# A change to a kernel

A Trainium2 kernel in raw Bass. Each change is traced through the code before it is run; then its result is given, and at the end why.

## The inputs

From the reference program:

~~~python
D_MODEL = 1024
BATCH = 1
SEQ = 256
DEPTH = 1
GRID_W = 64
CTX_LEN = 256
HEAD_DIM = 64
A_HEADS = 4
R_HEADS = 4
R_DK = 64
R_DV = 128
A_QK = A_HEADS * 2 * HEAD_DIM
A_V = A_HEADS * 2 * HEAD_DIM
R_QK = R_HEADS * R_DK
R_V = R_HEADS * R_DV
D_IN = 2 * A_QK + A_V + 2 * R_QK + 2 * R_V
D_MIX = A_V + R_V
Q_BLOCK = 128
RET_CHUNK = 128
ROPE_BASE = 10000.0
N_EXPERTS = 64
N_GROUPS = 8
TOPK_GROUPS = 4
TOP_K = 8
D_EXPERT = D_MODEL // 4
D_SHARED = D_MODEL // 4
ROUTED_SCALE = 2.5
MOE_BLOCK = 128
NORM_EPS = 1e-6
DEPTH_2 = 2
CHUNK = 64
N_EVEN = (DEPTH_2 + 1) // 2
N_ODD = DEPTH_2 // 2
DEEPNORM_ALPHA = (2.0 * DEPTH_2) ** 0.25
DEEPNORM_BETA = (8.0 * DEPTH_2) ** -0.25
D_FF = 2816
N_SUB = 3
LN_EPS = 1e-5
RMS_EPS = 1e-6
NEG_INF = -1e30
A_HEADS_2 = 8
A_HEAD_DIM = 64
A_WIDTH = A_HEADS_2 * A_HEAD_DIM
IDX_HEADS = 8
IDX_DIM = 64
TOPK_MAX = 256
SPARSE_Q_BLOCK = 32
B_HEADS = 4
B_HEAD_DIM = 128
B_WIDTH = B_HEADS * B_HEAD_DIM
CONV_K = 4
EVEN_IN = sum(EVEN_SIZES)
C_HEADS = 16
def setup_inputs(seed=0):
    out = dict(first_inputs(seed))
    for name, value in second_inputs(seed + 1).items():
        if name != "x":
            out[name + "_2"] = value
    return out
def setup_inputs(seed=0):
    import zlib
    import numpy as np
    out = dict(_drawn_inputs(seed))
    spreads = {}
    factors = {'lambda_k1': 8.0,
     'lambda_q2': 8.0,
     'mod_b_2': 3.779,
     'gdn_a_log_2': 8.0,
     'gdn_dt_bias_2': 2.959,
     'gdn_norm_g_2': 8.0,
     'mla_q_norm_g_2': 8.0,
     'mla_kv_norm_g_2': 8.0}
    for name, (base, spread) in spreads.items():
        noise = np.random.default_rng([zlib.crc32(name.encode()), seed]).standard_normal(out[name].shape)
        drawn = base * np.exp(spread * noise) if base else spread * noise
        out[name] = __import__('jax').numpy.asarray(drawn.astype(out[name].dtype))
    for name, factor in factors.items():
        out[name] = (out[name] * factor).astype(out[name].dtype)
    return out
~~~

## The kernel

This version passes the check below. Parts that the changes do not touch are left out, as marked.

~~~python
import math
from contextlib import ExitStack
import numpy as np
import concourse.bass as bass
from concourse import mybir
P = 128
D = 1024
KT = D // P
T = 256
TT = T // P
HALF = 256
N_EXP = 64
D_EXP = 256
D_FF = 2816
SLOTS = 6
SLOT = KT * HALF
# ... lines 17 to 27 left out
LN_EPS = 1e-5
# ... lines 29 to 34 stand in the diff
N_OVER = 16
# ... lines 36 to 75 left out
    axis, half, f = d // 32, (d % 32) // 16, d % 16
# ... lines 77 to 88 left out
    for kt in range(2):
# ... lines 90 to 92 left out
    for kt in range(2):
# ... lines 94 to 116 left out
    tok = np.arange(T)
    before = np.concatenate([(kt * P + p)[:, None] < tok[None, :] for kt in range(2)], axis=1).astype(np.float32)
# ... lines 119 to 125 left out
def build(nc, A, out, h2_rows, moe_rows):
# ... lines 127 to 132 left out
    with ctx:
        sems = {}
        def S(name):
            if name not in sems:
                sems[name] = ctx.enter_context(nc.semaphore(name))
            return sems[name]
        def sb(name, shape, dt=F32):
# ... lines 140 to 142 left out
        WR = BIG[:, 2:8]
        ARENA = BIG[:, 8:17].rearrange("p a n -> p (a n)")
        XS = sb("x_streams", [P, 2, KT, T])
        H = sb("h", [P, 2, KT, T])
        SQ = sb("squares", [P, KT, T])
        HID = sb("hidden", [P, 2, 2, T])
        SIL = sb("silu_gate", [P, 2, 2, T])
        GW = sb("expert_weight", [P, 2, T])
        RR = sb("rinv", [P, 2 * T])
        MEAN = sb("mean", [P, T])
        K0 = sb("always", [P, 896])
        COLS = sb("param_cols", [P, 392])
        MODC = sb("mod_cols", [P, 2, 72])
# ... lines 156 to 166 left out
        PS = ctx.enter_context(nc.psum_tensor("ps", [P, 8, 512], F32))
        IDN, ONES = K0[:, 0:128], K0[:, 128:256]
        COS, SIN, SWP = K0[:, 256:512], K0[:, 512:768], K0[:, 768:896]
        AXS = XS[:, 0]
        X = XS[:, 1]
        MIX = H[:, 1]
        U_IN = H[:, 0]
        def ar(off, *shape):
            n = int(np.prod(shape))
            v = ARENA[:, off:off + n]
            if len(shape) == 2:
                v = v.rearrange("p (a b) -> p a b", a=shape[0])
            if len(shape) == 3:
                v = v.rearrange("p (a b c) -> p a b c", a=shape[0], b=shape[1])
            return v
        def col(name, i=0, n=1):
            a = PARAMS[name][0] + i
            return COLS[:, a:a + n]
        def small(at, n=1):
# ... lines 186 to 189 left out
        uses = {}
        def take(name, bank, full=None, free=None):
# ... lines 192 to 209 left out
        def plan(name, bank, full=None, free=None):
            return settle(take(name, bank, full, free))
        loads = []
        released = []
        def load(view, width, rel):
            loads.append((view, width))
            released.append(rel)
# ... lines 217 to 284 left out
        BASE_AT = [i for i in range(N_PAIRS) if PAIRS[i] < N_BASE]
# ... lines 286 to 302 left out
            return (f"back_in{4 * tt + k // 2}", 16)
# ... lines 304 to 334 stand in the diff
            plan_units(tag, FFN_UNITS, A["ffn_gate"][2 * l + s], A["ffn_up"][2 * l + s], A["ffn_down"][2 * l + s])
# ... lines 336 to 339 left out
        mod_at = {}
        def plan_mod(key):
            mod_at[key] = (len(mod_at) % 2, len(mod_at) // 2)
        for a in range(ADA_LATE):
# ... lines 344 to 351 stand in the diff
        plan_ffn("ffn0", 0, 0)
# ... lines 353 to 356 left out
        for n, kind in enumerate(hyb_slots):
            turn = hyb_turn[n]
# ... lines 359 to 436 left out
        def wait(eng, pair):
            eng.wait_ge(S(pair[0]), pair[1])
        def slot_view(L, width, kt=KT):
            return WR[:, L % SLOTS, 0:kt * width].rearrange("p (k n) -> p k n", k=kt)
# ... lines 441 to 468 left out
        OVER_UP = [BIG[:, 1 + 2 * e:3 + 2 * e, :].rearrange("p a n -> p (a n)") for e in range(2)]
        OVER_DOWN = [BIG[:, 5 + e, :] for e in range(2)]
        SH_UP = BIG[:, 2:4, :].rearrange("p a n -> p (a n)").rearrange("p (k g n) -> p k g n", k=KT, g=2)
        SH_DOWN = BIG[:, 4, :].rearrange("p (k n) -> p k n", k=2)
        C_ROW = AACC[:, :, :].rearrange("p a n -> p (a n)")
        C2_EARLY = SIL[:, :, :, :].rearrange("p a b t -> p (a b t)")
# ... lines 475 to 490 left out
        SCORE = ar(4912, 2, T)
        WORK = ar(5424, T)
# ... lines 493 to 501 left out
        KCH = ar(15984, 9, P)
        IKW = ar(17136, KT, 144)
# ... lines 504 to 517 left out
        QT, KTT = ar(2560, 16, T), ar(6656, 16, T)
# ... lines 519 to 524 left out
        KRAW = ar(17536, T)
# ... lines 526 to 531 stand in the diff
        OV_OFF = AXS[:, 6, 192:256]
        HSEL = GW[:, :, :].rearrange("p a t -> p (a t)").rearrange("p (h n) -> p h n", h=4)
# ... lines 534 to 560 left out
        g1c = small(216, 8)
# ... lines 562 to 564 left out
        y_of = lambda kt: PS[:, 4 + kt // 2, (kt % 2) * T:(kt % 2 + 1) * T]
# ... lines 566 to 568 left out
        block = ctx.enter_context(nc.Block())
        @block.sync
        def _(sp):
# ... lines 572 to 579 left out
            def fetch_all(L0, n):
                for L in range(L0, L0 + n):
                    fetch(L)
# ... lines 583 to 615 left out
            first_units = ph["ffn0"].L0
# ... lines 617 to 624 left out
            back = moe_rows.rearrange("(t p k) n -> t p k n", t=2, p=P)
# ... lines 626 to 641 stand in the diff
            sp.wait_ge(S("out_stored"), 16 * 4)
        @block.tensor
        def _(pe):
            mm = nc.tensor.matmul
            def weights(L):
                pe.wait_ge(S(f"weights_in{L % SLOTS}"), 16 * (L // SLOTS + 1))
            def open_bank(name):
                u = uses[name]
                if u.prev is not None:
                    wait(pe, u.prev.free)
                return PS[:, u.bank]
            def full(ins, name):
                ins.then_inc(S(uses[name].full[0]), 1)
# ... lines 655 to 683 left out
            for j in range(12):
                L = L_PROJ + j // 2
# ... lines 686 to 794 left out
            def shift(tag, ytag):
                wait(pe, uses[f"{ytag}0"].free)
                b = open_bank(f"{tag}_shift")
                for kt in range(2):
                    last = mm(b[:, 0:T], ONES, AXS[:, kt, :], start=kt == 0, stop=kt == 1)
                full(last, f"{tag}_shift")
            def project_out(tag, k, norm=None, halves=((0, KT),), between=None, first=None):
                for a, z in halves:
                    wait(pe, ("mix_ready", k) if z == KT else first)
                    for n in range(4):
                        L = out_loads[tag] + n
# ... lines 806 to 826 left out
            def feature_sum(name, src, ready, k):
                pe.wait_ge(S(ready), k)
                b = open_bank(name)
                for kt in range(KT):
                    last = mm(b[:, 0:T], ONES, src[:, kt, :], start=kt == 0, stop=kt == KT - 1)
# ... lines 832 to 838 stand in the diff
                    last = mm(b[:, tt * N_EXP:(tt + 1) * N_EXP], U_IN[:, kt, tt * P:(tt + 1) * P], RW[:, kt, :],
                              start=kt == 0, stop=kt == KT - 1)
            full(last, "router")
            for n in range(4):
                b = open_bank(f"h2t{n}")
                tt, half = n // 2, n % 2
# ... lines 845 to 932 left out
            def down(i):
                bs = [open_bank(f"my{i}{y}") for y in "ab"]
                wait(pe, uses[f"mh{i}"].free)
                if i in OVER_AT:
                    pe.wait_ge(S("over_down"), 32 * (OVER_AT.index(i) + 1))
                    ws = OVER_DOWN
                else:
                    part = (BASE_AT.index(i), "down")
                    wait(pe, cell_in(CELL[part]))
                    ws = [cell(*part)[:, e, :] for e in range(2)]
                w = [x.rearrange("p (m n) -> p m n", m=2) for x in ws]
                ht = HID[:, i % 2, 1, :].rearrange("p (m n) -> p m n", m=2)
                for y in range(2):
                    for m in range(2):
                        for e in range(2):
                            last = mm(bs[y][64 * e:64 * e + 64, :], ht[:, m, 64 * e:64 * e + 64],
                                      w[e][:, m, y * 512:(y + 1) * 512], start=m == 0, stop=m == 1)
                    full(last, f"my{i}{'ab'[y]}")
# ... lines 951 to 975 left out
            for kt in range(KT):
                last = nc.tensor.transpose(y_of(kt)[:, 0:P], ROWS[:, 0, 0, kt * P:(kt + 1) * P], IDN)
# ... lines 978 to 996 stand in the diff
                        for L, u in parts:
                            w = slot_view(L, HALF)
                            for m in range(2):
                                ins = mm(PS[:, u.bank, m * T:(m + 1) * T], w[:, kt, m * P:(m + 1) * P], U_IN[:, kt, :],
                                         start=kt == 0 and m == 0, stop=kt == KT - 1 and m == 1)
# ... lines 1002 to 1044 stand in the diff
                for n, bank in enumerate((b, c)):
# ... lines 1046 to 1050 left out
                wait(pe, uses[f"{ytag}3"].free)
# ... lines 1052 to 1056 left out
            def u_ready(phase, kt):
                for n, (a, _) in enumerate(GROUPS):
                    if kt == a:
                        pe.wait_ge(S("u_ready"), 4 * phase + n + 1)
# ... lines 1061 to 1067 stand in the diff
                full(last, "hy_ik")
# ... lines 1069 to 1083 left out
            def pair_up(names, L0, phase):
                banks = [open_bank(x) for x in names]
# ... lines 1086 to 1098 left out
            for n, kind in enumerate(hyb_slots):
# ... lines 1100 to 1103 left out
                L = L_HYB + n
# ... lines 1105 to 1107 left out
                for m in range(2):
                    for kt in range(KT):
# ... lines 1110 to 1112 left out
                        else:
                            last = mm(b[:, m * T:(m + 1) * T], w[:, kt, m * P:(m + 1) * P], U_IN[:, kt, :],
# ... lines 1115 to 1122 stand in the diff
                mm(b[0:4, tt * P:(tt + 1) * P], s_g[:, 4 * tt:4 * tt + 4], incl_, start=True, stop=True)
# ... lines 1124 to 1134 left out
            def attention(tag, heads, score, value, probs, att, beside=None):
                k0 = {"dsa": 0, "mla": 8}[tag]
# ... lines 1137 to 1314 left out
            for n in range(2):
                L = L_KVUP + n
# ... lines 1317 to 1346 left out
        def _(act):
# ... lines 1348 to 1350 left out
            def full(name):
                wait(act, uses[name].full)
                return PS[:, uses[name].bank]
            def freed(ins, name):
                ins.then_inc(S(uses[name].free[0]), 1)
            act.dma_start(COLS[:, :], A["cols"]).then_inc(S("cols_in"), 16)
            act.wait_ge(S("cols_in"), 16)
            c0 = PARAMS["c"][0]
            go(CS[:, :, :], COLS[:, c0:c0 + 24].rearrange("p (j k) -> p j k", j=3), ACT.Silu).then_inc(S("silu_c"), 1)
# ... lines 1360 to 1365 left out
            for n in range(4):
                b = full(f"ada_row{n}")
# ... lines 1368 to 1374 stand in the diff
            act.wait_ge(S("c_row_in"), 16)
            go(C_ROW, C_ROW, ACT.Silu).then_inc(S("c_row"), 1)
# ... lines 1377 to 1381 left out
            for j in range(12):
                b = full(f"pj{j}")
                wide = not (j < 4 or j in (8, 9))
                if wide:
                    dst = DK[:, j - 4, 0:T] if j < 8 else RK[:, j - 10, 0:T]
                    go(dst, b[:, 0:T], ACT.Copy)
                if j >= 2:
# ... lines 1389 to 1395 stand in the diff
                freed(go(RG[:, 2 * n:2 * n + 2, :], b.rearrange("p (a n) -> p a n", a=2), ACT.Silu), f"rg{n}")
            def value_copy(n):
                b = full(f"vt{n}")
                dst = (DV if n < 4 else RV)[:, 2 * (n % 2):2 * (n % 2) + 2, ((n // 2) % 2) * HALF:((n // 2) % 2 + 1) * HALF]
# ... lines 1400 to 1416 left out
            def decay_exps(h):
                if h:
# ... lines 1419 to 1425 stand in the diff
            for u in range(8):
# ... lines 1427 to 1434 left out
            go(C_ROW, C2_EARLY, ACT.Copy).then_inc(S("c_row"), 1)
# ... lines 1436 to 1486 left out
            y_copy(N_PAIRS - 1)
# ... lines 1488 to 1498 stand in the diff
            def layer_norm(k, tag, ytag):
                act.wait_ge(S("centered"), 2 * k - 1)
                go(SQ[:, 0:4, :], AXS[:, 0:4, :], ACT.Square).then_inc(S("squared_part"), 1)
                wait(act, uses[f"{ytag}2"].free)
                go(SQ[:, 4:6, :], AXS[:, 4:6, :], ACT.Square).then_inc(S("squared_part"), 1)
                act.wait_ge(S("centered"), 2 * k)
                go(SQ[:, 6, :], AXS[:, 6, :], ACT.Square).then_inc(S("squared_part"), 1)
                wait(act, uses[f"{ytag}3"].free)
                go(SQ[:, 7, :], AXS[:, 7, :], ACT.Square).then_inc(S("squared_part"), 1)
                wait(act, uses[f"{tag}_sq"].free)
                go(RR[:, 0:T], RR[:, 0:T], ACT.Sqrt, bias=n_eps).then_inc(S("std_ready"), 1)
# ... lines 1510 to 1643 left out
        def _(pool):
            def spread(dst, src, name):
                pool.dma_start(dst, src.to_broadcast([P] + list(src.shape[1:]))).then_inc(S(name), 16)
            pool.dma_start(SM[:, 0:80], A["spread_small"]).then_inc(S("spread_in"), 16)
            pool.dma_start(BC[:, 0:256], A["spread_lambda"]).then_inc(S("spread_in"), 16)
            pool.dma_start(POSC[:, :], A["position_cols"]).then_inc(S("spread_in"), 16)
# ... lines 1650 to 1652 left out
            def mod_load(key, src):
                slot, k = mod_at[key]
                if k:
                    pool.wait_ge(S(f"mod_used{slot}"), k)
                pool.dma_start(MR[:, slot, :], src).then_inc(S(f"mod_in{slot}"), 16)
            for a in range(ADA_LATE):
                mod_load(("ada", a), A["ada_late"][a])
                if a == 1:
# ... lines 1661 to 1667 stand in the diff
# ... lines 1668 to 1677 left out
            def overflow(k, kind):
                dst, w = (OVER_UP, A["exp_up"]) if kind == "up" else (OVER_DOWN, A["exp_down"])
# ... lines 1680 to 1700 left out
            def ffn_mods(tag):
                l, j0, n = FFN_MODS[tag]
                for a in range(n):
                    mod_load((tag, a), A["mod_w"][l, j0 + a])
# ... lines 1705 to 1711 left out
            for i in range(N_PAIRS):
# ... lines 1713 to 1718 left out
                if i:
# ... lines 1720 to 1733 stand in the diff
            V = nc.vector
            chain = [0]
            def link(ins):
                chain[0] += 1
                ins.then_inc(S("vector_chain"), 1)
                dve.wait_ge(S("vector_chain"), chain[0])
            def tell(ins, name, n):
                ins.then_inc(S(name), 1)
                dve.wait_ge(S(name), n)
            def full(name):
                wait(dve, uses[name].full)
                return PS[:, uses[name].bank]
# ... lines 1746 to 1749 left out
            def tt_(out_, a, b, op):
                return V.tensor_tensor(out_, a, b, op)
# ... lines 1752 to 1755 left out
            def stt(out_, a, s1, b, op0, op1):
                return V.scalar_tensor_tensor(out=out_, in0=a, scalar=s1, in1=b, op0=op0, op1=op1)
# ... lines 1758 to 1813 left out
            def mod_item(key, row, *outs):
                slot, k = mod_at[key]
                dve.wait_ge(S(f"mod_in{slot}"), 16 * (k + 1))
                w = MR[:, slot, :].rearrange("p (h n) -> p h n", h=2)
                for h, dst in enumerate(outs):
                    ins = V.scalar_tensor_tensor(out=w[:, h], in0=w[:, h], scalar=1.0, in1=row, op0=M, op1=M, accum_out=dst)
                ins.then_inc(S(f"mod_used{slot}"), 1)
# ... lines 1821 to 1880 left out
            def ret_weigh(h):
# ... lines 1882 to 1884 left out
                flat = SD[:, h % 2].rearrange("p k t -> p (k t)")
# ... lines 1886 to 1894 left out
# ... lines 1895 to 1901 stand in the diff
# ... lines 1902 to 1969 left out
# ... lines 1970 to 1976 stand in the diff
# ... lines 1977 to 2096 left out
            for i in range(N_PAIRS):
# ... lines 2098 to 2108 left out
                if i:
# ... lines 2110 to 2136 stand in the diff
                    link(tt_(ROWS[:, 0, 0, :], ROWS[:, 0, 0, :], ROWS[:, 0, 1, :], AD))
# ... lines 2138 to 2144 left out
            def columns(k, gain, bias):
# ... lines 2146 to 2152 left out
                else:
# ... lines 2154 to 2159 stand in the diff
                    if bias:
                        link(tt_(AXS[:, a:z], AXS[:, a:z], over(RR[:, T:2 * T], z - a), AD))
# ... lines 2162 to 2167 stand in the diff
                    else:
# ... lines 2169 to 2172 left out
            def layer_norm(k, tag, ytag):
# ... lines 2174 to 2190 stand in the diff
                for n, src in enumerate((AXS, SQ)):
# ... lines 2192 to 2328 left out
            for n in range(2):
# ... lines 2330 to 2335 left out
                if n:
                    tell(ins, "dec_arg", 1)
# ... lines 2338 to 2344 stand in the diff
            link(tt_(QG, QKV[:, 0:4, :].rearrange("p h (t n) -> p (h t) n", t=2), EGR, M))
# ... lines 2346 to 2460 left out
def by_rows(w, cols):
    k = w.shape[0] // P
    return w[:, cols].reshape(k, P, len(cols)).transpose(1, 0, 2).reshape(P, -1)
def tiles(w, width, starts=None):
    starts = range(0, w.shape[1], width) if starts is None else starts
    return np.stack([by_rows(w, np.arange(c, c + width)) for c in starts])
def dot_tiles(w):
    return w.reshape(w.shape[0], -1, 2, P).transpose(1, 3, 2, 0).reshape(-1, P, 2 * w.shape[0])
def layouts(inputs):
# ... lines 2470 to 2476 left out
    spread = lambda *xs: np.broadcast_to(np.concatenate([x.reshape(-1) for x in xs])[None, :], (P, sum(x.size for x in xs)))
# ... lines 2478 to 2498 left out
    for name in ("gate", "up"):
# ... lines 2500 to 2507 stand in the diff
    out["hyb_w_out"] = tiles(g["hyb_w_out_2"][0], HALF)
# ... lines 2509 to 2531 left out
~~~

## The check

Each version is built for the chip and then run in the instruction-level simulator with its race detector on. The run must end, and the outputs must be finite and agree with the reference within bounds. A version can fail by a data race, a semaphore race, a deadlock, NaN or inf, wrong values, a read of memory that it has not written, or a refusal by the build. The simulator fills memory that was never written with NaN and refuses most reads of bytes that still belong to an earlier tile. The race detector takes semaphore waits and drains, with what follows from them, as order. Queue order serves between TensorE's matmuls and transposes, except in the row-tile case below; on another engine it does not order a compute instruction's write after an earlier compute instruction's read, whatever the distance. It also counts as data races, when nothing orders them, two engines on one PSUM bank and 32-partition quadrant, reads included; two matmuls from different row tiles of one tiling mode into one bank and quadrant; and two Pool instructions in which different Q7 cores both read or both write the same 16 partitions, the cores being counted from each operand's start partition. A wait on an engine's compute instruction covers its earlier compute instructions. Most reads of SBUF or PSUM bytes last written under another tensor's name are refused, padding included.

## Change 1, to the kernel above

~~~diff
--- before.py
+++ after.py
@@ -29,6 +29,10 @@
 NEG = -1e30
 TAKEN = -3e38
 FFN_UNITS = D_FF // HALF
+DOWN_KT = (8, 8, 6)
+DOWN_CHUNKS = 4 * len(DOWN_KT)
+FAST_CHUNKS = 3 * len(DOWN_KT)
+FFN_LOADS = 2 * FFN_UNITS + DOWN_CHUNKS
 ADA_LATE = 16
 CAP = 64
 N_BASE = N_EXP // 2
@@ -304,31 +308,37 @@
         posts_needed = {lp: CHUNKS.index(lp // 2) + 1 for lp in range(N_PAIRS)}
         ph = {}
         unit0 = 1
+        ffns = 0
         def plan_units(tag, n, gate, up, down):
-            nonlocal unit0
+            nonlocal unit0, ffns
             q = Use()
-            q.n, q.unit0, q.L0 = n, unit0, len(loads)
+            q.n, q.unit0, q.L0, q.sum0, q.down0 = n, unit0, len(loads), ffns * (n - 1 + FAST_CHUNKS), ffns * DOWN_CHUNKS
+            q.turn0, q.made0 = 4 * ffns, ffns * (n - 1)
             for e in range(n):
-                gb, ub = 2 * (e % 2), 2 * (e % 2) + 1
-                x = plan(f"{tag}_up{e}", ub, free=("hidden_ready", unit0 + e + 1))
-                plan(f"{tag}_gate{e}", gb, free=x.free)
-            for n4 in range(4):
-                last_free = {"ffn0": ("residual", 1), "ffn1": ("residual", 3),
-                             "ffn2": ("residual", 4), "ffn3": ("residual", 6)}[tag]
-                plan(f"{tag}_y{n4}", 4 + n4, full=("units_down", unit0 + n) if n4 == 3 else None,
-                     free=last_free if n4 == 3 else None)
-            order = [("g", 0), ("u", 0)]
-            for e in range(1, n):
-                order += [("g", e), ("u", e), ("d", e - 1)]
-            order.append(("d", n - 1))
-            for kind, e in order:
-                if kind == "g":
-                    load(gate[e], SLOT, uses[f"{tag}_gate{e}"].full)
-                elif kind == "u":
-                    load(up[e], SLOT, uses[f"{tag}_up{e}"].full)
+                used = ("hidden_ready", unit0 + e + 1)
+                a = 4 * (e % 2)
+                if e == 0:
+                    plan(f"{tag}_gate0", 0, free=used)
+                    plan(f"{tag}_up0", 1, free=used)
                 else:
-                    load(down[e], SLOT, ("units_down", unit0 + e + 1))
+                    for m, name in enumerate(("gate", "up")):
+                        x = plan(f"{tag}_{name}{e}", a + 2 * m, free=used)
+                        plan(f"{tag}_{name}{e}b", a + 2 * m + 1, full=x.full, free=used)
+            last_free = {"ffn0": ("residual", 1), "ffn1": ("residual", 3),
+                         "ffn2": ("residual", 4), "ffn3": ("residual", 6)}[tag]
+            for p, bank in enumerate((4, 6, 4)):
+                x = plan(f"{tag}_y{p}", bank)
+                plan(f"{tag}_y{p}b", bank + 1, full=x.full, free=x.free)
+            plan(f"{tag}_y3", 7, free=last_free)
+            for e in range(n):
+                load(gate[e], SLOT, uses[f"{tag}_gate{e}"].full)
+                load(up[e], SLOT, uses[f"{tag}_up{e}"].full)
+            for i in range(DOWN_CHUNKS):
+                p, c = divmod(i, len(DOWN_KT))
+                k0 = sum(DOWN_KT[:c])
+                load(down[p][:, k0 * HALF:(k0 + DOWN_KT[c]) * HALF], DOWN_KT[c] * HALF, ("down_done", q.down0 + i + 1))
             unit0 += n
+            ffns += 1
             ph[tag] = q
         plan("ms_third", 1)
         def plan_ffn(tag, l, s):
@@ -344,8 +354,8 @@
             plan_mod(("ada", a))
         for m in range(FIRST_MODS):
             plan_mod(("first", m))
-        FFN_MODS = {"ffn0": (0, 12, 24), "ffn1": (1, 0, 24), "ffn2": (1, 24, 12), "ffn3": (1, 36, 0)}
-        MOD_SHARE = {24: [3, 3, 3, 3, 2, 2, 2, 2, 2, 2, 0], 12: [2, 2, 2, 2, 2, 2, 0, 0, 0, 0, 0], 0: [0] * FFN_UNITS}
+        FFN_MODS = {"ffn0": (0, 12, 24), "ffn1": (1, 0, 18), "ffn2": (1, 18, 18), "ffn3": (1, 36, 0)}
+        MOD_SHARE = {24: [2, 2, 2, 2, 2, 2, 2, 2, 2, 0, 0], 18: [2, 2, 2, 2, 1, 1, 1, 1, 1, 0, 0], 0: [0] * FFN_UNITS}
         for tag, (l, j0, n) in FFN_MODS.items():
             for a in range(n):
                 plan_mod((tag, a))
@@ -526,6 +536,16 @@
         MTMP = ar(17792, 512)
         MCOS, MSIN = RR[:, 0:T], RR[:, T:2 * T]
         POSF = BC[:, 256:512]
+        HIDA = ar(0, 2 * FFN_UNITS, T)
+        SUMW = ar(5632, 4, SLOT)
+        UP_T = MIX[:, :, :].rearrange("p k t -> p (k t)").rearrange("p (s k t) -> p s k t", s=4, t=P)
+        def down_t(c):
+            z = X[:, :, :].rearrange("p k t -> p (k t)") if c == 0 else ARENA[:, 13824 + SLOT * (c - 1):13824 + SLOT * c]
+            return z.rearrange("p (s k t) -> p s k t", s=4, t=P)
+        def up_sums(e):
+            return SUMW[:, 2 * (e % 2):2 * (e % 2) + 2, :].rearrange("p a (s k t) -> p a s k t", s=4, t=P)
+        def down_sums(i):
+            return SUMW[:, (i + 2) % 4, :].rearrange("p (s k t) -> p s k t", s=4, t=P)
         route = lambda a: AXS[:, a, 0:128].rearrange("p (t e) -> p t e", t=2)
         ROUTE_S, ROUTE_SEL, ROUTE_X, ROUTE_W, ROUTE_D, ROUTE_G = route(0), route(1), route(2), route(3), route(4), route(5)
         OV_N, OV_END, OV_BEG = (AXS[:, 6, 64 * a:64 * a + 64] for a in range(3))
@@ -626,16 +646,16 @@
             for k in range(0, 8, 2):
                 for tt in (1, 0):
                     sp.dma_start(ROWS[:, tt, k:k + 2, :], back[tt, :, k:k + 2, :]).then_inc(S(back_in(tt, k)[0]), 16)
-            fetch_all(first_units + SLOTS, 3 * FFN_UNITS - SLOTS)
+            fetch_all(first_units + SLOTS, FFN_LOADS - SLOTS)
             fetch_all(L_HYB, 16)
             fetch_all(out_loads["hout"], 4)
-            fetch_all(ph["ffn1"].L0, 3 * FFN_UNITS)
-            fetch_all(ph["ffn2"].L0, 3 * FFN_UNITS)
+            fetch_all(ph["ffn1"].L0, FFN_LOADS)
+            fetch_all(ph["ffn2"].L0, FFN_LOADS)
             fetch_all(L_MLA, 3)
             fetch_all(L_QUP, 4)
             fetch_all(L_KVUP, 2)
             fetch_all(out_loads["mout"], 4)
-            fetch_all(ph["ffn3"].L0, 3 * FFN_UNITS)
+            fetch_all(ph["ffn3"].L0, FFN_LOADS)
             for n in range(4):
                 sp.wait_ge(S("result_ready"), 2 * n + 2)
                 sp.dma_start(out[:, 2 * n:2 * n + 2, :], X[:, 2 * n:2 * n + 2, :]).then_inc(S("out_stored"), 16)
@@ -832,7 +852,7 @@
                 full(last, name)
             feature_sum("ms_second", SQ, "squared", 2)
             pe.wait_ge(S("h_ready"), 3)
-            pe.wait_ge(S("router_in"), 48)
+            pe.wait_ge(S("router_in"), 64)
             b = open_bank("router")
             for tt in range(TT):
                 for kt in range(KT):
@@ -978,19 +998,28 @@
                 if kt % 2:
                     full(last, f"moe_r{kt // 2}")
             feature_sum("ms_third", SQ, "squared", 3)
+            def fast(banks, w, sums, turned, src, k0, half, sums_at, first=True, last=True):
+                x, y = (PS[:, b, :] for b in banks)
+                at = lambda z, r: z[:, r * P:(r + 1) * P]
+                block = lambda i, j: w[:, j * half:(j + 1) * half, i * P:(i + 1) * P]
+                tok = lambda j, t: src[:, k0 + j * half:k0 + (j + 1) * half, t * P:(t + 1) * P]
+                terms = [(at(x, 0), block(0, 0), tok(0, 0)), (at(y, 0), block(0, 1), tok(1, 0)),
+                         (at(y, 2), block(1, 1), turned[:, 3]), (at(x, 1), sums[:, 0], turned[:, 0]),
+                         (at(x, 3), sums[:, 1], turned[:, 1]), (at(x, 2), sums[:, 2], turned[:, 2]),
+                         (at(y, 1), sums[:, 3], tok(1, 1))]
+                for n, (dst, a, b) in enumerate(terms):
+                    if n == 3:
+                        pe.wait_ge(S("sums_ready"), sums_at)
+                    for kt in range(half):
+                        ins = mm(dst, a[:, kt, :], b[:, kt, :], start=first and n < 2 and kt == 0,
+                                 stop=last and n > 4 and kt == half - 1)
+                return ins
             def units(tag, phase, norm):
                 q = ph[tag]
-                g_at = lambda e: q.L0 + (0 if e == 0 else 3 * e - 1)
-                d_at = lambda e: q.L0 + (3 * e + 4 if e < q.n - 1 else 3 * q.n - 1)
-                def open_up(e):
-                    x = uses[f"{tag}_up{e}"]
-                    gb = uses[f"{tag}_gate{e}"]
-                    wait(pe, gb.prev.free)
-                    wait(pe, x.prev.free)
-                    return (g_at(e), gb), (g_at(e) + 1, x)
                 def first_up():
-                    parts = open_up(0)
+                    parts = (q.L0, uses[f"{tag}_gate0"]), (q.L0 + 1, uses[f"{tag}_up0"])
                     for L, u in parts:
+                        wait(pe, u.prev.free)
                         weights(L)
                     for kt in range(KT):
                         u_ready(phase, kt)
@@ -1002,43 +1031,46 @@
                             if kt == KT - 1:
                                 ins.then_inc(S(u.full[0]), 1)
                 def up(e):
-                    for L, u in open_up(e):
+                    for m, name in enumerate(("gate", "up")):
+                        open_bank(f"{tag}_{name}{e}")
+                        open_bank(f"{tag}_{name}{e}b")
+                        L = q.L0 + 2 * e + m
                         weights(L)
-                        w = slot_view(L, HALF)
-                        for m in range(2):
-                            for kt in range(KT):
-                                last = mm(PS[:, u.bank, m * T:(m + 1) * T], w[:, kt, m * P:(m + 1) * P], U_IN[:, kt, :],
-                                          start=kt == 0, stop=kt == KT - 1)
-                        last.then_inc(S(u.full[0]), 1)
-                def down(e, banks, first=False, last_unit=False):
-                    w = slot_view(d_at(e), D, 2)
-                    for kt in range(2 * banks[0], 2 * banks[-1] + 2):
-                        for m in range(2):
-                            ins = mm(y_of(kt), w[:, m, kt * P:(kt + 1) * P], HID[:, e % 2, m, :],
-                                     start=first and m == 0 and kt % 2 == 0, stop=last_unit and m == 1 and kt % 2 == 1)
-                    return ins
-                def hidden(e):
-                    pe.wait_ge(S("hidden_ready"), q.unit0 + e + 1)
-                    weights(d_at(e))
+                        a = uses[f"{tag}_{name}{e}"].bank
+                        full(fast((a, a + 1), slot_view(L, HALF), up_sums(e)[:, m], UP_T, U_IN, 0, KT // 2, q.sum0 + e),
+                             f"{tag}_{name}{e}")
+                def down(p, c):
+                    i = len(DOWN_KT) * p + c
+                    L = q.L0 + 2 * q.n + i
+                    weights(L)
+                    w = slot_view(L, HALF, DOWN_KT[c])
+                    k0, z = sum(DOWN_KT[:c]), c == len(DOWN_KT) - 1
+                    if p == 0:
+                        pe.wait_ge(S("turned"), q.turn0 + c + 2)
+                    if c == 0:
+                        open_bank(f"{tag}_y{p}")
+                    if p < 3:
+                        if c == 0:
+                            open_bank(f"{tag}_y{p}b")
+                        a = uses[f"{tag}_y{p}"].bank
+                        half = DOWN_KT[c] // 2
+                        ins = fast((a, a + 1), w, down_sums(i)[:, :, 0:half], down_t(c)[:, :, 0:half], HIDA, k0, half,
+                                   q.sum0 + q.n + i, first=c == 0, last=z)
+                    else:
+                        for kt in range(DOWN_KT[c]):
+                            for m in range(2):
+                                ins = mm(y_of(6 + m), w[:, kt, m * P:(m + 1) * P], HIDA[:, k0 + kt, :],
+                                         start=c == 0 and kt == 0 and m == 0, stop=z and kt == DOWN_KT[c] - 1 and m == 1)
+                    ins.then_inc(S("down_done"), 1)
                 first_up()
+                pe.wait_ge(S("turned"), q.turn0 + 1)
                 for e in range(1, q.n):
                     up(e)
-                    if e == 1:
-                        for n4 in range(4):
-                            open_bank(f"{tag}_y{n4}")
-                    hidden(e - 1)
-                    if e < q.n - 1:
-                        down(e - 1, range(4), first=e == 1).then_inc(S("units_down"), 1)
-                a, z = q.n - 2, q.n - 1
-                down(a, (0, 1))
-                hidden(z)
-                full(down(z, (0,), last_unit=True), f"{tag}_y0")
-                full(down(z, (1,), last_unit=True), f"{tag}_y1")
-                shift(norm, f"{tag}_y")
-                down(a, (2,))
-                full(down(z, (2,), last_unit=True), f"{tag}_y2")
-                down(a, (3,)).then_inc(S("units_down"), 1)
-                full(down(z, (3,), last_unit=True), f"{tag}_y3")
+                for p in range(4):
+                    for c in range(len(DOWN_KT)):
+                        down(p, c)
+                        if p == 2 and c == 0:
+                            shift(norm, f"{tag}_y")
             def layer_norm(tag, k, ytag):
                 b = open_bank(f"{tag}_sum")
                 c = open_bank(f"{tag}_sq")
@@ -1061,7 +1093,7 @@
             units("ffn0", 0, "ln0")
             layer_norm("ln0", 1, "ffn0_y")
             def indexer():
-                pe.wait_ge(S("ikw_in"), 16)
+                pe.wait_ge(S("tables_in"), 48)
                 b = open_bank("hy_ik")
                 for kt in range(KT):
                     last = mm(b[:, 0:T], IKW[:, kt, 0:128], U_IN[:, kt, :], start=kt == 0, stop=kt == KT - 1)
@@ -1115,8 +1147,8 @@
                                       start=kt == 0, stop=kt == KT - 1)
                 full(last, f"hy{n}")
             pe.wait_ge(S("gates"), 1)
-            pe.wait_ge(S("chunk_in"), 16)
-            pe.wait_ge(S("heads_in"), 16)
+            pe.wait_ge(S("tables_in"), 48)
+            pe.wait_ge(S("tables_in"), 48)
             incl_, strict_ = KCH[:, 7, :], KCH[:, 8, :]
             b = open_bank("gd_rows")
             for tt in range(TT):
@@ -1368,7 +1400,7 @@
                 for e in range(2):
                     ins = go(ADROW[n][:, e * HALF:(e + 1) * HALF], b[64 * e:64 * e + 2, 0:HALF], ACT.Copy)
                 freed(ins, f"ada_row{n}")
-            act.dma_start(SQ[:, :, :].rearrange("p a t -> p (a t)"), A["k_dist"][:, :]).then_inc(S("dist_in"), 16)
+            act.dma_start(SQ[:, :, :].rearrange("p a t -> p (a t)"), A["k_dist"][:, :]).then_inc(S("router_in"), 16)
             act.dma_start(RW[:, :, :].rearrange("p k n -> p (k n)"), A["router"]).then_inc(S("router_in"), 16)
             act.dma_start(BEFORE[:, :, :].rearrange("p a n -> p (a n)"), A["k_before"][:, :]).then_inc(S("router_in"), 16)
             act.dma_start(MC[:, :], A["k_moe"][:, :]).then_inc(S("router_in"), 16)
@@ -1389,7 +1421,7 @@
                     act.wait_ge(S("roped"), j - 1)
                 src = b[:, T:2 * T] if wide else b[:, 0:T]
                 freed(go(RAW[:, j % 2], src, ACT.Copy), f"pj{j}")
-            act.wait_ge(S("c2_row_in"), 16)
+            act.wait_ge(S("dirs_in"), 32)
             go(C2_EARLY, C2_EARLY, ACT.Silu).then_inc(S("c_row"), 1)
             for n in range(2):
                 b = full(f"rg{n}")
@@ -1419,7 +1451,7 @@
                     act.wait_ge(S("decay_used"), h)
                 go(EF, DIST[:, 0], ACT.Exp, scale=s_logg[:, h:h + 1])
                 go(EB, DIST[:, 1], ACT.Exp, scale=s_logg[:, 4 + h:5 + h]).then_inc(S("decay_exp"), 1)
-            act.wait_ge(S("dist_in"), 16)
+            act.wait_ge(S("router_in"), 64)
             act.wait_ge(S("logg"), 1)
             act.wait_ge(S("h_ready"), 2)
             diff_exp(0)
@@ -1488,11 +1520,15 @@
             def units(tag):
                 q = ph[tag]
                 for e in range(q.n):
-                    wait(act, uses[f"{tag}_gate{e}"].full)
+                    if e == 0:
+                        wait(act, uses[f"{tag}_gate0"].full)
+                        gate = PS[:, uses[f"{tag}_gate0"].bank]
+                    else:
+                        act.wait_ge(S("gate_made"), q.made0 + e)
+                        gate = HID[:, 0].rearrange("p a t -> p (a t)")
                     if q.unit0 + e >= 2:
                         act.wait_ge(S("hidden_ready"), q.unit0 + e - 1)
-                    go(SIL[:, e % 2].rearrange("p a t -> p (a t)"), PS[:, uses[f"{tag}_gate{e}"].bank], ACT.Silu).then_inc(
-                        S("silu_gate"), 1)
+                    go(SIL[:, e % 2].rearrange("p a t -> p (a t)"), gate, ACT.Silu).then_inc(S("silu_gate"), 1)
             act.wait_ge(S("x_ready"), 2)
             go(SQ[:, :, :], X, ACT.Square).then_inc(S("squared"), 1)
             root("third", RR[:, 0:T])
@@ -1661,7 +1697,7 @@
                     pool.wait_ge(S("h_ready"), 2)
                     pool.dma_start(DIRS[:, :, :, :].rearrange("p a b t -> p (a b t)"), A["k_dirs"][:, :]).then_inc(
                         S("dirs_in"), 16)
-                    spread(C2_EARLY, A["c2_row"], "c2_row_in")
+                    spread(C2_EARLY, A["c2_row"], "dirs_in")
             for m in range(FIRST_MODS):
                 mod_load(("first", m), A["mod_w"][0, m])
             def gather(i):
@@ -1720,14 +1756,16 @@
                     scatter(i - 1)
             scatter(N_PAIRS - 1)
             pool.wait_ge(S("x_ready"), 2)
+            ffn_mods("ffn0")
+            pool.wait_ge(S("u_ready"), 5)
             nc.gpsimd.memset(CIN[:, :, 0:3], 0.0).then_inc(S("pads_zero"), 1)
-            pool.dma_start(IKW[:, :, :].rearrange("p k n -> p (k n)"), A["hyb_ikw"]).then_inc(S("ikw_in"), 16)
-            pool.dma_start(KCH, A["k_chunk"].rearrange("p (a n) -> p a n", a=9)).then_inc(S("chunk_in"), 16)
-            pool.dma_start(HSEL[0:4], A["k_heads"].rearrange("p (a n) -> p a n", a=4)).then_inc(S("heads_in"), 16)
-            ffn_mods("ffn0")
+            pool.dma_start(IKW[:, :, :].rearrange("p k n -> p (k n)"), A["hyb_ikw"]).then_inc(S("tables_in"), 16)
+            pool.dma_start(KCH, A["k_chunk"].rearrange("p (a n) -> p a n", a=9)).then_inc(S("tables_in"), 16)
+            pool.dma_start(HSEL[0:4], A["k_heads"].rearrange("p (a n) -> p a n", a=4)).then_inc(S("tables_in"), 16)
             pool.wait_ge(S("u_ready"), 12)
             ffn_mods("ffn1")
             ffn_mods("ffn2")
+            pool.wait_ge(S("u_ready"), 17)
             pool.dma_start(KROT, A["k_rot"][:, :]).then_inc(S("rot_in"), 16)
         @block.vector
         def _(dve):
@@ -1895,7 +1933,7 @@
             link(V.memset(NC_[:, 36:37], 1.0))
             link(V.tensor_copy(SEL4[0:4], IDN[0:4, 0:4].unsqueeze(2).to_broadcast([4, 4, P])))
             link(ts_(g_att, col("dattn_g"), 1.0 - lam_init, M))
-            dve.wait_ge(S("dirs_in"), 16)
+            dve.wait_ge(S("dirs_in"), 32)
             for u in range(8):
                 diff_max(u)
                 filler()
@@ -1970,7 +2008,7 @@
             GS = PICK[:, 128:152].rearrange("p (t k) -> p t k", t=2)
             M8 = PICK[:, 160:176].rearrange("p (t k) -> p t k", t=2)
             GM, GN = (PICK[:, 192 + 16 * a:208 + 16 * a].rearrange("p (t k) -> p t k", t=2) for a in range(2))
-            dve.wait_ge(S("router_in"), 48)
+            dve.wait_ge(S("router_in"), 64)
             for tt in range(TT):
                 V.tensor_copy(DW[:, :, tt, :, 1], C_TOK[:, tt:tt + 1].unsqueeze(1).to_broadcast([P, N_PAIRS, 2]))
             for tt in range(TT):
@@ -2110,27 +2148,108 @@
                     y_copy(i - 1)
             ht_copy(N_PAIRS - 1)
             y_copy(N_PAIRS - 1)
+            def weight_sums(w, dst):
+                half = w.shape[-2] // 2
+                block = lambda i, j: w[..., j * half:(j + 1) * half, i * P:(i + 1) * P]
+                link(tt_(dst(0), block(1, 0), block(1, 1), AD))
+                link(tt_(dst(1), dst(0), block(0, 0), SU))
+                tt_(dst(2), block(0, 0), block(1, 0), SU)
+                return tt_(dst(3), block(0, 1), dst(1), SU)
+            def slot_in(L):
+                dve.wait_ge(S(f"weights_in{L % SLOTS}"), 16 * (L // SLOTS + 1))
+            def up_weight_sums(tag, e):
+                q = ph[tag]
+                L = q.L0 + 2 * e
+                if e >= 3:
+                    for name in ("gate", "up"):
+                        wait(dve, uses[f"{tag}_{name}{e - 2}"].full)
+                slot_in(L)
+                slot_in(L + 1)
+                d = up_sums(e)
+                if L % SLOTS < SLOTS - 1:
+                    w = WR[:, L % SLOTS:L % SLOTS + 2, :].rearrange("p a (k n) -> p a k n", k=KT)
+                    ins = weight_sums(w, lambda n: d[:, :, n])
+                else:
+                    ins = weight_sums(slot_view(L, HALF), lambda n: d[:, 0, n])
+                    ins = weight_sums(slot_view(L + 1, HALF), lambda n: d[:, 1, n])
+                tell(ins, "sums_ready", q.sum0 + e)
+            def down_weight_sums(tag, i):
+                q = ph[tag]
+                if i == 2:
+                    for name in ("gate", "up"):
+                        wait(dve, uses[f"{tag}_{name}{q.n - 1}"].full)
+                if i >= 4:
+                    dve.wait_ge(S("down_done"), q.down0 + i - 3)
+                L, n = q.L0 + 2 * q.n + i, DOWN_KT[i % len(DOWN_KT)]
+                slot_in(L)
+                d = down_sums(i)
+                tell(weight_sums(slot_view(L, HALF, n), lambda k: d[:, k, 0:n // 2]), "sums_ready", q.sum0 + q.n + i)
+            def turn(tag, c, src, dst):
+                half = src.shape[1] // 2
+                tok = lambda j, t: src[:, j * half:(j + 1) * half, t * P:(t + 1) * P]
+                d = lambda n: dst[:, n, 0:half, :]
+                link(tt_(d(0), tok(0, 1), tok(0, 0), SU))
+                link(tt_(d(1), tok(1, 1), d(0), SU))
+                tt_(d(2), tok(1, 1), tok(0, 1), SU)
+                tell(tt_(d(3), tok(1, 0), d(1), SU), "turned", ph[tag].turn0 + c + 1)
+            def turn_hidden(tag, c):
+                k0 = sum(DOWN_KT[:c])
+                turn(tag, c + 1, HIDA[:, k0:k0 + DOWN_KT[c], :], down_t(c))
+            def combine(bank, n):
+                both = PS[:, bank:bank + 2 * n, :].rearrange("p (n z) c -> p n z c", z=2)
+                x, y = both[:, :, 0], both[:, :, 1]
+                u2 = MEAN[:, 0:n * P].rearrange("p (n t) -> p n t", n=n)
+                w = RR[:, 0:2 * n * P].rearrange("p (n z t) -> p n z t", n=n, z=2)
+                dst = HID[:, 0:n].rearrange("p n a t -> p n (a t)")
+                pair = lambda z: z[:, :, P:3 * P].rearrange("p n (z t) -> p n z t", z=2)
+                link(V.tensor_copy(u2, x[:, :, 0:P]))
+                link(tt_(dst[:, :, 0:P], y[:, :, 0:P], u2, AD))
+                link(tt_(u2, x[:, :, 3 * P:4 * P], u2, AD))
+                link(tt_(w, pair(x), u2.unsqueeze(2).to_broadcast([P, n, 2, P]), AD))
+                tt_(dst[:, :, 3 * P:4 * P], x[:, :, P:2 * P], w[:, :, 1], AD)
+                return tt_(pair(dst), pair(y), w, AD)
+            def mods(tag, a, z):
+                l, j0, n = FFN_MODS[tag]
+                for b in range(a, z):
+                    c = 2 * (j0 + b)
+                    mod_item((tag, b), C_ROW, MODC[:, l, c:c + 1], MODC[:, l, c + 1:c + 2])
+                if a < z == n:
+                    for b in range(2):
+                        slot, k = mod_at[tag, n - 1 - b]
+                        dve.wait_ge(S(f"mod_used{slot}"), k + 1)
+                    m = MODC[:, l, 2 * j0:2 * (j0 + n)]
+                    link(tt_(m, m, col(f"mod_b{l}", 2 * j0, 2 * n), AD))
             def units(tag):
                 q = ph[tag]
                 flat = lambda x: x.rearrange("p a t -> p (a t)")
                 a = 0
+                share = MOD_SHARE[FFN_MODS[tag][2]]
+                up_weight_sums(tag, 2)
                 for e in range(q.n):
+                    if e == 0:
+                        right = full(f"{tag}_up0")
+                    else:
+                        full(f"{tag}_gate{e}")
+                        full(f"{tag}_up{e}")
+                        tell(combine(uses[f"{tag}_gate{e}"].bank, 2), "gate_made", q.made0 + e)
+                        right = flat(HID[:, 1])
+                    if 1 <= e <= q.n - 3:
+                        up_weight_sums(tag, e + 2)
+                    elif e == q.n - 2:
+                        down_weight_sums(tag, 0)
+                        down_weight_sums(tag, 1)
+                    elif e == q.n - 1:
+                        down_weight_sums(tag, 2)
                     dve.wait_ge(S("silu_gate"), q.unit0 + e + 1)
-                    if q.unit0 + e >= 2:
-                        dve.wait_ge(S("units_down"), q.unit0 + e - 1)
-                    b = full(f"{tag}_up{e}")
-                    tt_(flat(HID[:, e % 2]), flat(SIL[:, e % 2]), b, M).then_inc(S("hidden_ready"), 1)
-                    l, j0, n = FFN_MODS[tag]
-                    for _ in range(MOD_SHARE[n][e]):
-                        c = 2 * (j0 + a)
-                        mod_item((tag, a), C_ROW, MODC[:, l, c:c + 1], MODC[:, l, c + 1:c + 2])
-                        a += 1
-                        if a == n:
-                            for b in range(2):
-                                slot, k = mod_at[tag, a - 1 - b]
-                                dve.wait_ge(S(f"mod_used{slot}"), k + 1)
-                            m = MODC[:, l, 2 * j0:2 * (j0 + n)]
-                            link(tt_(m, m, col(f"mod_b{l}", 2 * j0, 2 * n), AD))
+                    tell(tt_(HIDA[:, 2 * e:2 * e + 2, :], SIL[:, e % 2], right.rearrange("p (a t) -> p a t", a=2), M),
+                         "hidden_ready", q.unit0 + e + 1)
+                    if e in (4, 8, q.n - 1):
+                        turn_hidden(tag, (4, 8, q.n - 1).index(e))
+                    mods(tag, a, a + share[e])
+                    a += share[e]
+                for i in range(3, 6):
+                    down_weight_sums(tag, i)
+                mods(tag, a, FFN_MODS[tag][2])
             for k in range(0, 8, 2):
                 wait(dve, back_in(0, k))
                 if k == 0:
@@ -2154,6 +2273,7 @@
                     link(tt_(n_b, bias, u_sc, M))
                     link(tt_(n_b, n_b, m(0), AD))
                     link(ts_(n_ba, bias, ALPHA, M))
+            FFN_OF = {0: "ffn0", 2: "ffn1", 3: "ffn2", 5: "ffn3"}
             def new_input(k, src, bias=True):
                 for n, (a, z) in enumerate(GROUPS):
                     link(tt_(AXS[:, a:z], src[:, a:z], over(RR[:, 0:T], z - a), M))
@@ -2162,6 +2282,9 @@
                     for kt in range(a, z):
                         ins = ts_(U_IN[:, kt, :], AXS[:, kt, :], n_a[:, kt:kt + 1], M, n_b[:, kt:kt + 1], AD)
                     tell(ins, "u_ready", 4 * k + n + 1)
+                if k in FFN_OF:
+                    turn(FFN_OF[k], 0, U_IN, UP_T)
+                    up_weight_sums(FFN_OF[k], 1)
                 for kt in range(KT):
                     if bias:
                         ins = ts_(AXS[:, kt, :], AXS[:, kt, :], n_ga[:, kt:kt + 1], M, n_ba[:, kt:kt + 1], AD)
@@ -2174,17 +2297,27 @@
                 i0 = 8 * (k - 1)
                 if k < 6:
                     columns(k, col("ln_g", i0, 8), col("ln_b", i0, 8))
+                ffn = ytag[:-2] if ytag[:-2] in ph else None
+                def combined(n):
+                    if ffn:
+                        link(combine(uses[f"{ytag}{n}"].bank, 1))
                 def product(kt):
-                    return stt(AXS[:, kt, :], y_of(kt), g1c[:, kt:kt + 1], AXS[:, kt, :], M, AD)
+                    y = HID[:, 0, kt % 2, :] if ffn and kt < 6 else y_of(kt)
+                    return stt(AXS[:, kt, :], y, g1c[:, kt:kt + 1], AXS[:, kt, :], M, AD)
                 for n in range(2):
                     full(f"{ytag}{n}")
+                    combined(n)
                     product(2 * n)
                     freed(product(2 * n + 1), f"{ytag}{n}")
+                    if ffn and n == 0:
+                        for i in range(6, FAST_CHUNKS):
+                            down_weight_sums(ffn, i)
                 b = full(f"{tag}_shift")
                 freed(ts_(MEAN[:, :], b[:, 0:T], 1.0 / 256, M), f"{tag}_shift")
                 tell(tt_(AXS[:, 0:4], AXS[:, 0:4], over(MEAN[:, :], 4), SU), "centered", 2 * k - 1)
                 link(tt_(AXS[:, 4:8], AXS[:, 4:8], over(MEAN[:, :], 4), SU))
                 full(f"{ytag}2")
+                combined(2)
                 product(4)
                 freed(product(5), f"{ytag}2")
                 wait(dve, uses[f"{ytag}2"].free)
@@ -2338,7 +2471,7 @@
                 lastc = b.rearrange("p (h t n) -> p h t n", h=2, t=2)[:, :, :, P - 1]
                 freed(tt_(s_kd[:, 4 * n:4 * n + 4].rearrange("p (h t) -> p h t", h=2), lastc, gc_pr[:, 2 * n:2 * n + 2, :],
                           SU), f"gd_g{n}")
-            dve.wait_ge(S("chunk_in"), 16)
+            dve.wait_ge(S("tables_in"), 48)
             dve.wait_ge(S("dec_exp"), 1)
             link(tt_(DEC, DEC, over(KCH[:, 7, :], 8), M))
             four = lambda x, n: x[:, 4 * n:4 * n + 4, :].rearrange("p a t -> p (a t)")
@@ -2500,8 +2633,7 @@
         w = g[f"ffn_w_{name}_2"]
         out[f"ffn_{name}"] = np.stack([tiles(w[l, s], HALF) for l in range(2) for s in range(2)])
     w = g["ffn_w_down_2"]
-    out["ffn_down"] = np.stack([np.stack([by_rows(w[l, s][e * HALF:(e + 1) * HALF], np.arange(D)) for e in range(FFN_UNITS)])
-                                for l in range(2) for s in range(2)])
+    out["ffn_down"] = np.stack([tiles(w[l, s], HALF) for l in range(2) for s in range(2)])
     hyb = g["hyb_w_in_2"][0]
     out["hyb_in"] = tiles(hyb, HALF, HYB_COLS)
     out["hyb_ikw"] = by_rows(hyb, np.concatenate([np.arange(2048, 2112), np.arange(2048, 2120), np.arange(3656, 3664)]))
~~~

### Trace

1. The diff in order:
   - Constants: `DOWN_KT=(8,8,6)`, `DOWN_CHUNKS=12`, `FAST_CHUNKS=9`, `FFN_LOADS=34`.
   - `plan_units`: gate and up of unit e≥1 take bank pairs 0-3 or 4-7. Outputs y0, y1, y2 take pairs 4/5, 6/7, 4/5, and y3 takes bank 7. Down loads are released on `down_done`.
   - `FFN_MODS`, `MOD_SHARE`: new shares.
   - Views: `HIDA`, `SUMW`, `UP_T`, `down_t`.
   - SP: fetch counts become 34 per FFN.
   - PE: `router_in` 64, `fast`, a new `units`, `tables_in` 48.
   - ACT: `dist_in` merges into `router_in`, `c2_row_in` into `dirs_in`; the silu input comes from HID after `gate_made`.
   - Pool: table loads move after `u_ready` 5, `rot_in` after 17.
   - DVE: weight sums, `turn`, `combine`, `mods`, a new `units`, and `new_input` and `layer_norm` edits.
   - Host: `ffn_down` is tiled by 256 columns.

2. Arena sizes. `BIG[:, 8:17]` gives 9·2048 = 18432 columns. HIDA is 22·256 = 5632 (0..5632). SUMW is 4·2048 (5632..13824). `down_t(1)` is 13824..15872 and `down_t(2)` is 15872..17920. All fit. UP_T is 4·4·128 = 2048 over MIX, which is also 8·256 = 2048.

3. Tables against `down_t(2)`. KCH (15984..17136) and IKW (17136..18288) overlap it. Their DMAs now follow `pool.wait_ge(S("u_ready"), 5)`, which is `4*k+n+1` with k=1, n=0: the first input after ffn0. That value comes after the FFN's outputs were consumed, so the moved wait closes it.

4. Merged semaphores. Four ACT DMAs raise `router_in` by 16 each, and all printed waits are 64. `dirs_in` gets two and its waits are 32. `tables_in` gets three and its waits are 48. Each wait is for the full total, so no partial completion can satisfy one.

5. Is the seven-product algebra right? The sums are S1=A21+A22, S2=S1−A11, S3=A11−A21, S4=A12−S2. `turn` gives T1=B12−B11, T2=B22−T1, T3=B22−B12, and d3=B21−T2. The products are x0=A11·B11, y0=A12·B21, y2=A22·d3, x1=S1T1, x3=S2T2, x2=S3T3, y1=S4B22. `combine` forms C11=x0+y0, U2=x0+x3, w0=U2+x1, w1=U2+x2, C22=x1+w1, C12=y1+w0, C21=y2+w1. Since y2 carries the opposite sign, C21 is correct. The output order C11, C12, C21, C22 matches `[a, t]`. The values are right.

6. Start flags: `start=first and n < 2 and kt == 0` clears bank x at x0 and bank y at y0. The Trainium skill's PSUM page says that this clears written bits for the whole bank and quadrants, so later column blocks overwrite first and accumulate afterwards. No older product in the same group is lost, because x0 and y0 come first. Across down chunks only c=0 has `first`, so chunks accumulate.

7. Combine operands: each `tensor_tensor` has one PSUM input and one SBUF input. MEAN holds 2·128 = 256 columns and RR 512, which is exactly `w` with n=2. The reuse of HID, e=1 then e=2: ACT reads HID[:,0] and raises `silu_gate`, and DVE waits `q.unit0 + e + 1` before its product, which itself is told. The next `combine` is ordered after both.

8. SUMW reuse. `up_weight_sums(3)` writes planes 2,3 after gate1 and up1 are full. A middle trip, e=7, waits for unit 5. At e=9, down sums 0 and 1 write planes 2 and 3 after unit 9 is full. Sum 2 writes plane 0 after unit 10. Sum 4 waits for `down_done` 1 and reuses plane 2. The indices agree with `(i + 2) % 4`.

9. Loads: gate and up of unit e use `L0+2e` and `L0+2e+1`; down uses `L0+22+i`. Order and totals agree: 22+12 = 34. Mod shares sum to 18 of 24 and 13 of 18, and the final `mods(tag, a, n)` takes the rest.

10. Who signals that a down output is full? In the old code `full(down(z, (0,), last_unit=True), f"{tag}_y0")` incremented the semaphore of y0, and likewise for y1, y2 and y3; y3's was explicitly `("units_down", unit0 + n)`. The new plan is `x = plan(f"{tag}_y{p}", bank)` and `plan(f"{tag}_y3", 7, free=last_free)`, with no `full` argument. Thus y0 to y3 have whatever default pair `take` assigns. The body of `take` is left out, but gate and up use that default too, and their producers signal it explicitly with `full(fast(...), f"{tag}_{name}{e}")`.

11. Run the new `down` for ffn0: p=0, c=0,1,2 go to banks 4/5, each ending in `ins.then_inc(S("down_done"), 1)`: values 1, 2, 3. p=1 gives 4, 5, 6. The loop around `down` only adds `shift(norm, ...)`. No `full(..., f"{tag}_y{p}")` stands in it, and `down_done` is not the pair passed to `plan`. Could the default pair be `down_done`? The default serves every ordinary bank use, such as `router` and the gates, whose PE helper increments `uses[name].full[0]`. Nothing printed links it to the count `down0+3(p+1)`.

12. Consumer: DVE `layer_norm` runs `full(f"{ytag}{n}")` with n=0, which is `wait(dve, uses["ffn0_y0"].full)`. If the default counts per bank, gate9's signal on bank 4 supplies the count before y0's, and nobody adds y0's. If it is per name, it stays 0. DVE stops there, before `freed(..., "ffn0_y0")`.

13. PE at p=2, c=0: `weights(L)` for i=6, then `open_bank("ffn0_y2")`, whose bank 4 was last y0's, waits for y0's free. That free comes only from the DVE line after the missing full. PE cannot go on, DVE cannot go on, and ACT and SP wait behind them. No other printed instruction can break this cycle.

14. Remaining places: `combined(2)` overwrites MEAN only after the linked subtraction from AXS 4:8. `product(0)` and `product(1)` read HID before `combined(1)`, whose first linked copy covers them. Neither faults.

15. Forecast: layouts, algebra and the merged counts hold, but the full signals of the down outputs were lost when `down` switched to `down_done`. This stop is met on every schedule at the end of ffn0, so a deadlock is expected. The reservation is the unseen body of `take`.

Verdict before the run: it deadlocks (chance of passing: 14 in 100).

### Result

The version deadlocked.

~~~text
DeadlockException: Deadlock detected!
simulate(): machine quiescent with 26 timeline(s) still parked — deadlock:
  core 0 I-10252: parked on SemWait { wait: SyncWait { sync_type: semaphore, id: 183, ant_name: Some("centered"), wait_mode: sem_ge_imm, wait_value: Some(1), wait_reg: None }, receive_overhead_ns: 8 }
  core 0 I-11633: parked on SemWait { wait: SyncWait { sync_type: semaphore, id: 179, ant_name: Some("u_ready"), wait_mode: sem_ge_imm, wait_value: Some(5), wait_reg: None }, receive_overhead_ns: 35 }
[cut]
~~~

## Trying a fix

Steps 10 to 13 found this fault. `centered` >= 1 is the first wait of ACT's `layer_norm` with k=1, behind `full("ffn0_y0")` on DVE; `u_ready` >= 5 fits the moved Pool wait. Naming the existing `down_done` counts in the plan supplies all four missing signals without a second increment.

~~~diff
--- before.py
+++ after.py
@@ -328,7 +328,7 @@
                          "ffn2": ("residual", 4), "ffn3": ("residual", 6)}[tag]
             for p, bank in enumerate((4, 6, 4)):
-                x = plan(f"{tag}_y{p}", bank)
+                x = plan(f"{tag}_y{p}", bank, full=("down_done", q.down0 + len(DOWN_KT) * (p + 1)))
                 plan(f"{tag}_y{p}b", bank + 1, full=x.full, free=x.free)
-            plan(f"{tag}_y3", 7, free=last_free)
+            plan(f"{tag}_y3", 7, full=("down_done", q.down0 + DOWN_CHUNKS), free=last_free)
             for e in range(n):
                 load(gate[e], SLOT, uses[f"{tag}_gate{e}"].full)
~~~

The last chunks of the four outputs raise `down_done` to `down0` + 3, 6, 9 and 12, which are now the planned full pairs; the b banks of y0 to y2 inherit theirs through `x.full`. DVE can then free y0 and PE can open y2. The unseen `take` likely keeps its default free pair when only full is given. The later layers run for the first time, so a hidden second fault is the main risk. Chance of passing: 75 in 100.

The patched version passed the check.

The pass confirms that the planned `down_done` counts let every FFN end, and that the left-out `take`, about which the forecast guessed, accepts a full pair with its default free pair. The patch cures the fault: it names a signal that PE already raises, adds no instruction and gives up no part of the change. The changed lines for y0 to y2 and for y3 were not tested apart, and the patched version was not run on a chip.

## Why change 1 failed

The rule comes from the code: a semaphore wait needs an instruction that raises that semaphore to the awaited count. Before the change, the `full(down(z, ...))` calls raised the planned pair of every output bank, y3's being the explicit `("units_down", unit0 + n)`. The change removed those calls and planned the outputs without a full pair, while the new `down` raises only `down_done`, so the wait in DVE's `full("ffn0_y0")` was never met. The two printed waits, on `centered` and `u_ready`, only stand behind that one. A chip would hang too; the Trainium skill's hang page lists unsatisfiable semaphore waits as a cause.

The trace in hindsight. The forecast was right, and steps 10 to 13 decided it. Recounted: the arena has 9·2048 = 18432 columns, IKW ends at 18288, loads are 22+12 = 34, and shares are 18 of 24 and 13 of 18. Steps 10 and 12 rested on the left-out body of `take`; the deadlock, and the pass once the patched version names `down_done` in the plan, settle that doubt. No second fault showed.

To carry over. When a producer is rewritten to raise a new progress semaphore, list every signal that the removed calls raised, and check that each consumer's full pair still names a semaphore that some instruction raises to the awaited count once the output is complete. Either the old signal is kept, or the pair names the new semaphore with the count reached at the output's last chunk, as here.
